# A change to a kernel

A Trainium2 kernel in raw Bass. Each change is traced through the code before it is run; then its result is given, and at the end why.

## The inputs

From the reference program:

~~~python
D_MODEL = 1024
BATCH = 1
SEQ = 1024
DEPTH = 1
DEC_BATCH = 8
DEC_SEQ = 4
PAST_LEN = 256
PAGE_SIZE = 128
N_META = 16
ATT_WIDTH = D_MODEL // 2
POOL_WIDTH = D_MODEL - ATT_WIDTH
N_ATT_HEADS = 4
HEAD_DIM = ATT_WIDTH // N_ATT_HEADS
QK_DIM = HEAD_DIM // 2
ROPE_DIM = QK_DIM // 4
ROPE_THETA = 500000.0
POOL_WINDOWS = (2, 4, 8, 16)
N_POOL_GROUPS = len(POOL_WINDOWS)
POOL_GROUP_DIM = POOL_WIDTH // N_POOL_GROUPS
POOL_STATE = max(POOL_WINDOWS) - 1
IN_WIDTH = 3 * ATT_WIDTH + POOL_WIDTH
N_KEYS = 128
N_EXPERTS = N_KEYS * N_KEYS
PEER_HEADS = 8
PEER_QDIM = 256
PEER_HALF = PEER_QDIM // 2
PEER_TOPK = 16
PEER_BLOCK = 128
Q_BLOCK = 128
EPS = 1e-6
NEG = -1e30
kernel_name = 'hymba_diffattn_pool_peer_step'
_drawn_inputs = setup_inputs
def setup_inputs(seed: int = 0) -> dict:
    key = jax.random.key(seed)
    ks = jax.random.split(key, 26)
    f32 = jnp.float32
    n_pages = PAST_LEN // PAGE_SIZE
    n_pool = (DEC_BATCH * n_pages * 5) // 4
    nrm = lambda k, s, sc: jax.random.normal(k, s, f32) * sc
    gain = lambda k, s: 1.0 + 0.05 * jax.random.normal(k, s, f32)
    perm = jax.random.permutation(ks[5], n_pool)[:DEC_BATCH * n_pages]
    return {
        'x_prompt': nrm(ks[0], (BATCH, SEQ, D_MODEL), 1.0),
        'x_sample': nrm(ks[1], (DEC_BATCH, DEC_SEQ, D_MODEL), 1.0),
        'cache_k': nrm(ks[2], (DEPTH, n_pool, PAGE_SIZE, N_ATT_HEADS, 2 * QK_DIM), 1.0),
        'cache_v': nrm(ks[3], (DEPTH, n_pool, PAGE_SIZE, N_ATT_HEADS, HEAD_DIM), 1.0),
        'state_pool': nrm(ks[4], (DEPTH, DEC_BATCH, POOL_STATE, POOL_WIDTH), 1.0),
        'page_table': perm.reshape(DEC_BATCH, n_pages).astype(jnp.int32),
        'meta_tokens': nrm(ks[6], (N_META, D_MODEL), 1.0),
        'norm1_g': gain(ks[7], (DEPTH, D_MODEL)),
        'w_in': nrm(ks[8], (DEPTH, D_MODEL, IN_WIDTH), D_MODEL ** -0.5),
        'q_norm_g': gain(ks[9], (DEPTH, QK_DIM)),
        'k_norm_g': gain(ks[10], (DEPTH, QK_DIM)),
        'lambda_q1': nrm(ks[11], (DEPTH, QK_DIM), 0.1),
        'lambda_k1': nrm(ks[12], (DEPTH, QK_DIM), 0.1),
        'lambda_q2': nrm(ks[13], (DEPTH, QK_DIM), 0.1),
        'lambda_k2': nrm(ks[14], (DEPTH, QK_DIM), 0.1),
        'subln_g': gain(ks[15], (DEPTH, HEAD_DIM)),
        'w_pool': nrm(ks[16], (DEPTH, N_POOL_GROUPS, POOL_GROUP_DIM, POOL_GROUP_DIM), POOL_GROUP_DIM ** -0.5),
        'b_pool': nrm(ks[17], (DEPTH, N_POOL_GROUPS, POOL_GROUP_DIM), 0.02),
        'pool_scale': gain(ks[18], (DEPTH, POOL_WIDTH)),
        'w_out': nrm(ks[19], (DEPTH, D_MODEL, D_MODEL), D_MODEL ** -0.5),
        'norm2_g': gain(ks[20], (DEPTH, D_MODEL)),
        'w_query': nrm(ks[21], (DEPTH, D_MODEL, PEER_HEADS * PEER_QDIM), D_MODEL ** -0.5),
        'sub_keys': nrm(ks[22], (DEPTH, PEER_HEADS, 2, N_KEYS, PEER_HALF), PEER_HALF ** -0.5),
        'w_u': nrm(ks[23], (DEPTH, N_EXPERTS, D_MODEL), D_MODEL ** -0.5),
        'w_v': nrm(ks[24], (DEPTH, N_EXPERTS, D_MODEL), 0.3),
    }
def setup_inputs(seed=0):
    import zlib
    import numpy as np
    out = dict(_drawn_inputs(seed))
    spreads = {}
    factors = {'b_pool': 3.407}
    for name, (base, spread) in spreads.items():
        noise = np.random.default_rng([zlib.crc32(name.encode()), seed]).standard_normal(out[name].shape)
        drawn = base * np.exp(spread * noise) if base else spread * noise
        out[name] = __import__('jax').numpy.asarray(drawn.astype(out[name].dtype))
    for name, factor in factors.items():
        out[name] = (out[name] * factor).astype(out[name].dtype)
    return out
~~~

## The kernel

This version passes the check below. Parts that the changes do not touch are left out, as marked.

~~~python
import math
from contextlib import ExitStack
import concourse.bass as bass
from concourse import mybir
import numpy as np
F32 = mybir.dt.float32
BF16 = mybir.dt.bfloat16
I32 = mybir.dt.int32
U32 = mybir.dt.uint32
ALU = mybir.AluOpType
ACT = mybir.ActivationFunctionType
AX = mybir.AxisListType
P = 128
D = 1024
DC = D // P
ATT = 512
HEADS = 4
QK = 64
ROPE = QK // 4
HALF = ROPE // 2
INW = 3 * ATT + 512
META = 16
SEQ = 1024
SEQS = 8
NEW = 4
PAST = 256
PAGE = 128
PAGES = PAST // PAGE
TILES = 9
LAST = TILES - 1
TAIL = META + SEQ - LAST * P
ROWS8 = TAIL + SEQS * NEW
KEYS = LAST * P
KTW = KEYS + ROWS8
WINDOWS = (2, 4, 8, 16)
STATE = 15
PH = 8
NK = 128
TOPK = 16
GROUPS = 2 * PH
PICKS = PH * TOPK
NEXP = NK * NK
EPS = 1e-6
NEG = -1e30
LAM_INIT = 0.8 - 0.6 * math.exp(-0.3 * 0)
SLOTS = 5
GRP = 4
SW = PAST + ROWS8
FOLD = 64
ROWSF = FOLD + ROWS8
TOPU = 10
_SHORT = -PICKS % SLOTS
_LONG = (PICKS - _SHORT * (SLOTS - 1)) // SLOTS
SLOT = [s for i in range(_LONG + _SHORT) for s in range(SLOTS - 1 if 10 <= i < 10 + _SHORT else SLOTS)]
USE = [SLOT[:k + 1].count(SLOT[k]) for k in range(PICKS)]
KVBUF = 3
EARLY = 1
def keys_of(t):
    return min(t + 1, LAST) * P
def blocks_of(t):
    return keys_of(t) // P
class Plan:
# ... lines 63 to 74 left out
    gate = top + tops
    promote = gate + 1
    sample0, samplew = project + 6, 20
    sample_out = sample0 + samplew * SEQS // GRP
    residual, x1n_free = 16, 24
    @classmethod
    def head(cls, k, at, h):
        return [i for i, a in enumerate(at) if k == cls.head0 + cls.headw * h + a]
    @classmethod
    def choice(cls, k):
        return [divmod(i, TOPU) for i in range(4 * TOPU) if k == cls.top + i * cls.tops // (4 * TOPU)]
class Counter:
    def __init__(self, eng):
        self.eng, self.count = eng, {}
    def __call__(self, sem, more=1):
        self.count[sem] = self.count.get(sem, 0) + more
        return self.count[sem]
    def settle(self):
        for sem, n in self.count.items():
            self.eng.sem_inc(sem, -n)
        self.count = {}
def build(nc, x, xT, g1T, w_in, gqk, cs, mt, mst, state, w_pool, b_poolT, scaleT, wqT, skT, g2T, g2b, lams,
          rows01, w_out, subT, mask, mext, msam, ktc, vc, pages, wuv, iota,
          y_all, k_all, v_all, p_last, state_old):
    with ExitStack() as ctx:
        def sb(name, n, dt=F32):
            return ctx.enter_context(nc.sbuf_tensor(name, [P, n], dt))
        def pb(name, n):
            return ctx.enter_context(nc.psum_tensor(name, [P, n], F32))
        def sem(name):
            return ctx.enter_context(nc.semaphore(name))
        sam_dram = nc.dram_tensor("sam_dram", [P, ATT], F32).ap()
        qp_dram = nc.dram_tensor("qp_dram", [TILES, P, 1024], F32).ap()
        big1 = sb("big1", 16384)
        big2 = sb("big2", 16384)
        KT = sb("KT", HEADS * KTW)
        V = sb("V", TILES * ATT)
# ... lines 112 to 120 left out
        fold_id = sb("fold_id", ROWS8)
        diag = sb("diag", SLOTS * P)
        idx_n = sb("idx_n", PICKS, I32)
        idx_c = sb("idx_c", PICKS, I32)
        gate_n = sb("gate_n", PICKS)
        gate_c = sb("gate_c", PICKS)
        dots = sb("dots", SLOTS)
        gel = sb("gel", SLOTS)
        amp = sb("amp", SLOTS)
        iota16 = sb("iota16", TOPK)
        sm = sb("sm", P)
# ... lines 132 to 134 left out
        w_out_sb = big1[:, 0:8192].rearrange("p (c n) -> p c n", c=DC)
        ring = [big1[:, 8192 + 2048 * i:8192 + 2048 * (i + 1)] for i in range(4)] + [slot5[:, :]]
        att = maskw
        w_route = big2[:, :].rearrange("p (c n) -> p c n", c=DC)
        KT3 = KT[:, :].rearrange("p (h n) -> p h n", h=HEADS)
        V3 = V[:, :].rearrange("p (t n) -> p t n", t=TILES)
        def part(lo, n):
            return big2[:, lo:lo + n]
# ... lines 143 to 173 left out
        QZ = diag[:, 0:P * (1 + HEADS)]
        AZ = ring[4][:, 0:P * (1 + 3 * HEADS)]
        PT = ring[4][:, P * (1 + 3 * HEADS):2 * D].rearrange("p (k n) -> p k n", k=3)
# ... lines 177 to 182 left out
        def col(i, n=1):
            return sm[:, i:i + n]
# ... lines 185 to 197 left out
        Y = pb("Y", 1024)
        S0 = pb("S0", 1024)
        S1 = pb("S1", 1024)
        T = pb("T", 512)
        O = pb("O", 512)
        S = [S0, S1]
# ... lines 204 to 209 left out
        pe_own, act_own, dve_own, pool_own = sem("pe_own"), sem("act_own"), sem("dve_own"), sem("pool_own")
# ... lines 211 to 270 left out
        kv_free = sem("kv_free")
        kv_in = [sem(f"kv_in{i}") for i in range(KVBUF)]
        sam_in = sem("sam_in")
        sam_min, sam_exp, sam_a = sem("sam_min"), sem("sam_exp"), sem("sam_a")
        sam_store, sam_kept = sem("sam_store"), sem("sam_kept")
        add_free, add_in = sem("add_free"), sem("add_in")
        qz_ready, qz_free = sem("qz_ready"), sem("qz_free")
        pt_ready = sem("pt_ready")
        idx_lo, idx_hi = sem("idx_lo"), sem("idx_hi")
        slot_free = [sem(f"slot_free{s}") for s in range(SLOTS)]
        landed = [sem(f"landed{s}") for s in range(SLOTS)]
        dot_ready = sem("dot_ready")
        diag_ready = sem("diag_ready")
        y_ready = sem("y_ready")
        y_free = sem("y_free")
        y_store = sem("y_store")
        y_stored = sem("y_stored")
        x1n_read = sem("x1n_read")
        gate_ready = sem("gate_ready")
        block = ctx.enter_context(nc.Block())
        def exp_of(c, t):
            return e_first[c] if t == 0 else [e0, e1][c][:, 0:keys_of(t)]
        def bank_of(c, t):
            return S0[:, 512 * c:512 * c + P] if t == 0 else S[c][:, 0:keys_of(t)]
        def tile_rows(t):
            return P if not isinstance(t, int) or t < LAST else ROWS8
        @block.sync
        def _(sp):
            n = Counter(sp)
            def head_load(t, par):
                sp.wait_ge(in_free, n(in_free))
                sp.dma_start(hxT[par], xT[t]).then_inc(xT_in[par], 16)
                sp.dma_start(hx[par], x[t]).then_inc(x_in[par], 16)
                sp.dma_start(hcs[par], cs[t]).then_inc(cs_in[par], 16)
                sp.dma_start(hmt[par], mt[t]).then_inc(mt_in[par], 16)
            def head_store(t, par):
                r = tile_rows(t)
                sp.wait_ge(k_store, n(k_store))
                sp.dma_start(k_all[t][0:r, :], hqk[par][0:r, 512:1024]).then_inc(stored, 16)
                sp.wait_ge(v_store, n(v_store))
                sp.dma_start(v_all[t][0:r, :], V3[0:r, t, :]).then_inc(stored, 16)
                if r < P:
                    sp.dma_start(p_last, hp[par][0:r, :]).then_inc(stored, 16)
                sp.wait_ge(qp_store, n(qp_store, 2))
                sp.dma_start(qp_dram[t], hqp[par]).then_inc(stored, 16)
                sp.wait_ge(stored, n(stored, 64 if r < P else 48))
                sp.sem_inc(qk_free, 1)
            sp.dma_start(hg1, g1T).then_inc(c_pool, 16)
            head_load(0, 0)
            for c in range(DC):
                sp.dma_start(w_in_sb[:, :, c, :], w_in[c].rearrange("p (q n) -> p q n", q=4)).then_inc(c_w_in[c], 16)
                if c == 3:
# ... lines 323 to 325 left out
                    sp.dma_start(g2c, g2T).then_inc(c_dve, 16)
                    sp.dma_start(subc, subT).then_inc(c_dve, 16)
                    sp.dma_start(r01, rows01).then_inc(c_dve, 16)
                    sp.dma_start(emask[:, :], mext).then_inc(c_dve, 16)
                    sp.dma_start(att[:, 0:256], lams).then_inc(c_dve, 16)
                    sp.dma_start(g2w[:, :], g2b).then_inc(c_dve, 16)
                    sp.dma_start(iota16[:, :], iota).then_inc(c_dve, 16)
            sp.dma_start(hwp, w_pool).then_inc(c_pe, 16)
            sp.dma_start(hst[0:SEQS * STATE, :], state).then_inc(c_pe, 16)
            sp.dma_start(hmst[0:SEQS * STATE, :], mst).then_inc(c_pe, 16)
            sp.dma_start(skT_sb, skT).then_inc(c_pe, 16)
            sp.dma_start(pt[0:1, :], pages).then_inc(c_sp, 16)
            sp.dma_start(state_old, state.rearrange("(b j) n -> b j n", b=SEQS)[:, NEW:STATE, :]).then_inc(stored, 16)
            sp.wait_ge(stored, n(stored, 16))
# ... lines 340 to 353 left out
            def a_load(t):
                sp.wait_ge(a_over, n(a_over))
                sp.dma_start(mask_sb, mask[t]).then_inc(mask_in, 16)
                sp.dma_start(qpw[:, :], qp_dram[t]).then_inc(qp_in, 16)
            def x_load(t):
                sp.wait_ge(x1n_free, n(x1n_free))
                sp.dma_start(x1n, x[t]).then_inc(x1_in, 16)
            def sample_load():
                for g in range(SEQS // GRP):
                    sp.dma_start(msam_sb[g], msam[g]).then_inc(sam_in, 16)
                sp.dma_start(sam_q.rearrange("p h n -> p (h n)"), qp_dram[LAST][:, 0:512]).then_inc(sam_in, 16)
                for i in range(2 * SEQS):
# ... lines 366 to 377 left out
            def y_out(t):
                r = tile_rows(t)
                sp.wait_ge(y_store, n(y_store))
                sp.dma_start(y_all[t][0:r, :], (aT if r == P else e0)[0:r, :]).then_inc(stored, 16)
                sp.wait_ge(stored, n(stored, 16))
                sp.sem_inc(y_stored, 1)
            a_load(0)
            x_load(0)
            sp.wait_ge(folded, n(folded))
            sp.dma_start(w_out_sb, w_out.rearrange("(c p) n -> p c n", p=P)).then_inc(wo_in, 16)
            sp.wait_ge(folded, n(folded))
            sample_load()
            a_load(1)
            n.settle()
            with sp.Fori(0, LAST - 1) as t:
                x_load(t + 1)
                a_load(t + 2)
                y_out(t)
                n.settle()
            x_load(LAST)
            sp.wait_ge(add_free, n(add_free))
# ... lines 399 to 402 left out
        def _(pool):
            n = Counter(pool)
            pool.memset(ident[:, :], 0.0).then_inc(pool_own, 1)
            pool.memset(hp[1], 0.0).then_inc(p0_ready, 1)
            pool.wait_ge(pool_own, n(pool_own))
            pool.affine_select(out=ident[:, :], in_=ident[:, :], compare_op=ALU.not_equal, fill=1.0,
                               base=0, pattern=[[-1, P]], channel_multiplier=1).then_inc(pool_own, 1)
            pool.wait_ge(pool_own, n(pool_own))
            pool.memset(fold_id[:, :], 0.0).then_inc(pool_own, 1)
            pool.wait_ge(pool_own, n(pool_own))
            for base in (0, -FOLD):
                pool.affine_select(out=fold_id[:, :], in_=fold_id[:, :], compare_op=ALU.not_equal, fill=1.0,
                                   base=base, pattern=[[-1, ROWS8]], channel_multiplier=1).then_inc(pool_own, 1)
                pool.wait_ge(pool_own, n(pool_own))
            pool.sem_inc(ident_pe, 1)
            pool.sem_inc(ident_act, 1)
            pool.wait_ge(c_pool, n(c_pool, 16))
            n.settle()
            def head(par):
                pool.wait_ge(xT_in[par], n(xT_in[par], 16))
                v = hxT[par].rearrange("p (c n) -> p c n", c=DC)
                pool.tensor_tensor(v, v, hg1.unsqueeze(2).to_broadcast([P, DC, P]), ALU.mult).then_inc(pool_own, 1)
                pool.wait_ge(pool_own, n(pool_own))
                pool.sem_inc(xg_ready, 1)
            with pool.Fori(0, LAST // 2):
                head(0)
                head(1)
                n.settle()
            head(0)
            pool.sem_inc(head_over, 1)
            n.settle()
            def gather(r, steps):
                for k in range(steps):
                    if k == 0:
                        pool.wait_ge(idx_lo, n(idx_lo))
                    if k == PICKS // 2:
                        pool.wait_ge(idx_hi, n(idx_hi))
                    pool.wait_ge(slot_free[SLOT[k]], n(slot_free[SLOT[k]]))
                    pool.indirect_dma_start(ring[SLOT[k]][0:r, :], None, wuv,
                                            bass.IndirectOffsetOnAxis(ap=idx_c[0:r, k:k + 1], axis=0)
                                            ).then_inc(landed[SLOT[k]], 16)
                n.settle()
            with pool.Fori(0, LAST):
                gather(P, PICKS)
            gather(ROWSF, PICKS // 2)
        @block.tensor
        def _(pe):
            n = Counter(pe)
            def head(par, first=False, last=False):
                pe.wait_ge(xg_ready, n(xg_ready))
                if first:
                    pe.wait_ge(z_free, n(z_free, 4))
                    for c in range(DC):
                        pe.wait_ge(c_w_in[c], n(c_w_in[c], 16))
                        for q in range(4):
                            mm = pe.matmul(zbank[q], hxT[par][:, c * P:(c + 1) * P], w_in_sb[:, q, c, :],
                                           start=(c == 0), stop=(c == DC - 1), skip_group_check=True)
                            if c == DC - 1:
                                mm.then_inc(z_ready, 1)
                else:
                    for q in range(4):
                        pe.wait_ge(z_free, n(z_free))
# ... lines 465 to 484 left out
                for g in range(4):
                    s = slice(g * P, (g + 1) * P)
                    pe.matmul(dTp[:, s], hp[par][:, s], hmt[par][:, s], start=True, stop=False)
                    mm = pe.matmul(dTp[:, s], hp[1 - par][:, s], hmt[par][:, 512 + g * P:512 + (g + 1) * P],
                                   start=False, stop=not last)
# ... lines 490 to 509 left out
            def fold(j):
                if j % 4 == 0:
                    pe.wait_ge(wq_in[j // 4], n(wq_in[j // 4], 16))
                pe.wait_ge(fold_free, n(fold_free))
                for c in range(DC):
                    mm = pe.matmul(fold_bank[j % 2][:, c * P:(c + 1) * P], wqT_sb[:, j, c * P:(c + 1) * P],
                                   skT_sb[:, j, :], start=True, stop=True)
                mm.then_inc(fold_ready, 1)
# ... lines 518 to 588 left out
            def sample_flip():
                pe.wait_ge(sam_a, n(sam_a))
                pe.wait_ge(t_free, n(t_free))
                pe.transpose(T[:, 0:P], Ps[:, 0:P], ident[:, :])
                pe.transpose(T[:, P:2 * P], Ps[:, P:2 * P], ident[:, :])
                pe.transpose(T[0:ROWS8, 2 * P:3 * P], Ps[:, 2 * P:SW], ident[:, :]).then_inc(t_ready, 1)
# ... lines 595 to 610 left out
            def flip_att():
                pe.wait_ge(att_ready, n(att_ready))
                pe.wait_ge(t_free, n(t_free))
                for h in range(HEADS):
                    mm = pe.transpose(T[:, h * P:(h + 1) * P], att[:, h * P:(h + 1) * P], ident[:, :])
                mm.then_inc(t_ready, 1)
            def project(u):
                c, m = divmod(u, 2)
                if u == 0:
                    pe.wait_ge(t_evac, n(t_evac))
                    pe.wait_ge(s_free, n(s_free))
                lhs = aT[:, c * P:(c + 1) * P] if c < HEADS else pyT[:, c - HEADS, :]
                mm = pe.matmul(S0[:, m * 512:(m + 1) * 512], lhs, w_out_sb[:, c, m * 512:(m + 1) * 512],
                               start=(c == 0), stop=(c == DC - 1), skip_group_check=True)
                if u == 2 * DC - 1:
                    mm.then_inc(proj_ready, 1)
            def flip_x1(m):
                if m == 0:
                    pe.wait_ge(x1_ready, n(x1_ready))
                pe.wait_ge(t_free, n(t_free))
                for i in range(4):
                    b = 4 * m + i
                    mm = pe.transpose(T[:, i * P:(i + 1) * P], x1n[:, b * P:(b + 1) * P], ident[:, :])
                mm.then_inc(t_ready, 1)
            def route(u):
                q, c = divmod(u, DC)
                if u == 0:
                    pe.wait_ge(t_evac, n(t_evac, 2))
                    pe.wait_ge(s_free, n(s_free))
                mm = pe.matmul(route_bank[q], aT[:, c * P:(c + 1) * P], w_route[:, c, q * 512:(q + 1) * 512],
                               start=(c == 0), stop=(c == DC - 1), skip_group_check=True)
                if c == DC - 1:
                    mm.then_inc(route_ready, 1)
            def a_part(k, t):
                at = Plan
                for h in range(HEADS):
                    for u in at.head(k, at.scores, h):
                        scores_of(h, u, t)
                    for m in at.head(k, at.flip, h):
                        flip(m, t)
                    for u in at.head(k, at.values, h):
                        values(h, u, t)
                if t == 0 and k == at.project:
                    pe.wait_ge(wo_ready, n(wo_ready))
                if t == 0 and k == at.route:
                    pe.wait_ge(route_w, n(route_w))
                if t == 0:
                    for g in range(SEQS // GRP):
                        s = at.sample0 + at.samplew * g
                        for i in range(GRP):
                            if k == s + 2 * i + 1:
                                sample_scores(GRP * g + i)
                            if k == s + 12 + 2 * i + 1:
                                sample_values(GRP * g + i)
                        if k == s + 10:
                            sample_flip()
                if k == at.flip_att:
                    flip_att()
                if at.project <= k < at.project + 2 * DC:
                    project(k - at.project)
                for m in range(2):
                    if k == at.flip_x1[m]:
                        flip_x1(m)
                if at.route <= k < at.route + 4 * DC:
                    route(k - at.route)
            def g_step(k, r, steps):
                s = SLOT[k]
                w = P if r == P else ROWS8
                if k == 0:
                    pe.wait_ge(y_free, n(y_free))
                pe.wait_ge(diag_ready, n(diag_ready))
                for m in range(2):
                    mm = pe.matmul(Y[0:w, m * 512:(m + 1) * 512], diag[0:r, s * P:s * P + w],
                                   ring[s][0:r, D + m * 512:D + (m + 1) * 512],
                                   start=(k == 0), stop=(k == steps - 1), skip_group_check=True)
                mm.then_inc(slot_free[s] if k < steps - 1 else y_ready, 1)
                if k == Plan.residual:
                    for m in range(2):
                        mm = pe.matmul(Y[0:w, m * 512:(m + 1) * 512], ident[:, 0:w], x1n[:, m * 512:(m + 1) * 512],
                                       start=False, stop=False, skip_group_check=True)
                    mm.then_inc(x1n_read, 1)
            for j in range(GROUPS):
                fold(j)
                for k in range(3 * j, 3 * j + 3):
                    a_part(k, 0)
            for k in range(3 * GROUPS, PICKS):
                a_part(k, 0)
            for t in range(LAST):
                for k in range(PICKS):
                    g_step(k, P, PICKS)
                    a_part(k, t + 1)
            for k in range(PICKS // 2):
                g_step(k, ROWSF, PICKS // 2)
        @block.scalar
        def _(act):
            n = Counter(act)
            act.sem_inc(z_free, 4)
            act.sem_inc(qTp_free, 1)
            act.sem_inc(t_free, 1)
            act.sem_inc(o_free, 1)
            act.wait_ge(eps_ready, n(eps_ready))
            n.settle()
            def head(par, t):
                act.wait_ge(x_in[par], n(x_in[par], 16))
# ... lines 715 to 740 left out
                act.activation(hdT, dTp, ACT.Copy).then_inc(dT_ready, 1)
            with act.Fori(0, LAST // 2) as j:
                head(0, 2 * j)
                head(1, 2 * j + 1)
# ... lines 745 to 752 left out
            def exps(c, t):
                last = t == LAST
                act.wait_ge(nm_ready, n(nm_ready))
                e = exp_of(c, t)
                act.activation(e, e, ACT.Exp, scale=-1.0, bias=nm[:, c:c + 1],
                               accum_out=sums[:, c:c + 1]).then_inc(act_own, 1)
                if last:
                    act.activation([ex0, ex1][c], [ex0, ex1][c], ACT.Exp, scale=-1.0, bias=nm[:, c:c + 1],
                                   accum_out=sums[:, 2 + c:3 + c]).then_inc(act_own, 1)
                act.wait_ge(act_own, n(act_own, 2 if last else 1))
                if c == 1:
                    act.sem_inc(exp_ready, 1)
            def evac(dst, src):
                act.wait_ge(t_ready, n(t_ready))
                act.activation(dst, src, ACT.Copy).then_inc(act_own, 1)
                act.wait_ge(act_own, n(act_own))
                act.sem_inc(t_free, 1)
                act.sem_inc(t_evac, 1)
# ... lines 771 to 823 left out
                        act.activation(work[:, q * 512:(q + 1) * 512], route_bank[q], ACT.Copy, scale=r2)\
                            .then_inc(act_own, 1)
                        act.wait_ge(act_own, n(act_own))
                        act.sem_inc(sc_ready, 1)
                        if q == 3:
                            act.sem_inc(s_free, 1)
                if k == at.gate + 1:
                    act.wait_ge(gexp_in, n(gexp_in))
                    act.activation(gate_n[:, :], gate_n[:, :], ACT.Exp).then_inc(gexp_out, 1)
            def g_step(k, r):
                s = SLOT[k]
                w = P if r == P else ROWS8
                act.wait_ge(dot_ready, n(dot_ready))
                act.activation(gel[0:r, s:s + 1], dots[0:r, s:s + 1], ACT.Gelu).then_inc(act_own, 1)
                act.wait_ge(act_own, n(act_own))
                if k == 0:
                    act.wait_ge(gate_ready, n(gate_ready))
                    act.activation(gate_c[:, :], gate_n[:, :], ACT.Copy).then_inc(act_own, 1)
                    act.wait_ge(act_own, n(act_own))
                    if r < P:
                        act.activation(gate_c[FOLD:ROWSF, 0:PICKS // 2], gate_n[0:ROWS8, PICKS // 2:], ACT.Copy)\
                            .then_inc(act_own, 1)
                        act.wait_ge(act_own, n(act_own))
                act.activation(amp[0:r, s:s + 1], gel[0:r, s:s + 1], ACT.Copy, scale=gate_c[0:r, k:k + 1])\
                    .then_inc(act_own, 1)
                act.wait_ge(act_own, n(act_own))
                act.activation(diag[0:r, s * P:s * P + w], (ident if r == P else fold_id)[0:r, 0:w], ACT.Copy,
                               scale=amp[0:r, s:s + 1]).then_inc(diag_ready, 1)
            for k in range(PICKS):
                a_part(k, 0)
            for t in range(LAST):
                for k in range(PICKS):
                    g_step(k, P)
                    a_part(k, t + 1)
            for k in range(PICKS // 2):
                g_step(k, ROWSF)
        @block.vector
        def _(dve):
            n = Counter(dve)
            dve.memset(eps, EPS).then_inc(dve_own, 1)
            dve.wait_ge(dve_own, n(dve_own))
            dve.sem_inc(eps_ready, 1)
            dve.sem_inc(in_free, 2)
            dve.sem_inc(qk_free, 2)
            dve.sem_inc(kTp_free, 1)
            dve.sem_inc(py_free, 1)
            dve.sem_inc(s_free, 1)
            dve.sem_inc(kv_free, KVBUF)
            dve.sem_inc(y_stored, 1)
            dve.sem_inc(slot_free[0], 1)
            dve.sem_inc(slot_free[1], 1)
            dve.sem_inc(x1n_free, 1)
            dve.wait_ge(c_dve, n(c_dve, 10 * 16))
            for i in range(2):
                dve.tensor_tensor_reduce(out=att[:, i * 128:i * 128 + QK], in0=att[:, i * 128:i * 128 + QK],
                                         in1=att[:, i * 128 + QK:(i + 1) * 128], scale=1.0, scalar=0.0,
                                         op0=ALU.mult, op1=ALU.add, accum_out=lamt[:, i:i + 1]).then_inc(dve_own, 1)
                dve.wait_ge(dve_own, n(dve_own))
            dve.sem_inc(lam_ready, 1)
            dve.sem_inc(a_over, 1)
            n.settle()
            def head(par, t):
                dve.wait_ge(sq_ready, n(sq_ready))
# ... lines 887 to 937 left out
            dve.wait_ge(dve_own, n(dve_own))
            dve.tensor_scalar(coef[:, 1:2], lamt[:, 0:1], -LAM_INIT, None, ALU.add).then_inc(dve_own, 1)
            dve.wait_ge(dve_own, n(dve_own))
            dve.memset(coef[:, 0:1], 1.0).then_inc(dve_own, 1)
# ... lines 942 to 946 left out
            def fold(j):
                dve.wait_ge(fold_ready, n(fold_ready))
                dve.tensor_tensor(w_route[:, :, j * P:(j + 1) * P],
                                  fold_bank[j % 2][:, :].rearrange("p (c n) -> p c n", c=DC),
                                  g2c.unsqueeze(2).to_broadcast([P, DC, P]), ALU.mult).then_inc(dve_own, 1)
                dve.wait_ge(dve_own, n(dve_own))
                dve.sem_inc(fold_free, 1)
                if j % (GROUPS // 2) == GROUPS // 2 - 1:
                    dve.sem_inc(folded, 1)
            def scale_w_out():
                dve.sem_inc(route_w, 1)
                dve.wait_ge(wo_in, n(wo_in, 16))
                for c in range(HEADS):
                    dve.tensor_scalar(w_out_sb[:, c, :], w_out_sb[:, c, :], subc, 1.0 - LAM_INIT, ALU.mult, ALU.mult)\
                        .then_inc(dve_own, 1)
                dve.wait_ge(dve_own, n(dve_own, HEADS))
                dve.sem_inc(wo_ready, 1)
# ... lines 964 to 987 left out
            def combine(part, t):
                last, e0, e1 = t == LAST, exp_of(0, t), exp_of(1, t)
                if part == 0:
# ... lines 991 to 995 left out
                    dve.wait_ge(dve_own, n(dve_own))
                    dve.tensor_tensor(rc, rc, coef[:, 2:4] if last else coef[:, 0:2], ALU.mult).then_inc(dve_own, 1)
                    dve.wait_ge(dve_own, n(dve_own))
                    dve.tensor_scalar(e1, e1, rc[:, 1:2], None, ALU.mult).then_inc(dve_own, 1)
                    if last:
                        dve.tensor_scalar(ex1, ex1, rc[:, 1:2], None, ALU.mult).then_inc(dve_own, 1)
                    dve.wait_ge(dve_own, n(dve_own, 2 if last else 1))
                else:
                    dve.scalar_tensor_tensor(e0, e0, rc[:, 0:1], e1, ALU.mult, ALU.add).then_inc(dve_own, 1)
                    if last:
                        dve.scalar_tensor_tensor(ex0, ex0, rc[:, 0:1], ex1, ALU.mult, ALU.add).then_inc(dve_own, 1)
                    dve.wait_ge(dve_own, n(dve_own, 2 if last else 1))
                    dve.sem_inc(a_ready, 1)
            def sample(k, g, s):
# ... lines 1010 to 1033 left out
                if k == s + 10:
# ... lines 1035 to 1038 left out
                    dve.wait_ge(dve_own, n(dve_own))
                    dve.tensor_scalar(Ps, Ps, src, None, ALU.mult).then_inc(sam_a, 1)
                for i in range(GRP):
                    b = GRP * g + i
                    if k == s + 12 + 2 * i:
                        if i == 0:
                            dve.wait_ge(pt_ready, n(pt_ready))
                        else:
                            dve.wait_ge(qz_free, n(qz_free))
                            dve.sem_inc(kv_free, 1)
                        for kind in range(PAGES + 1):
                            r = slice(0, P if kind < PAGES else ROWS8)
                            src4 = PT[r, kind, i * 32:(i + 1) * 32].rearrange("p (h n) -> p h n", h=HEADS)
                            to = AZ[r, P + P * HEADS * kind:P + P * HEADS * (kind + 1)]\
# ... lines 1053 to 1057 left out
                if k == s + 19:
                    dve.wait_ge(qz_free, n(qz_free))
                    dve.sem_inc(kv_free, 1)
            def sample_out():
                dve.tensor_copy(sam_o, sam_y).then_inc(dve_own, 1)
                dve.wait_ge(dve_own, n(dve_own))
                dve.sem_inc(sam_store, 1)
                dve.sem_inc(y_free, 1)
                for s in range(2, SLOTS):
                    dve.sem_inc(slot_free[s], 1)
            def top16(values, indices, source, which, lo):
                m = len(which)
                for g in which:
                    dve.max(values[:, g, lo:lo + 8], source[:, g, :]).then_inc(dve_own, 1)
                dve.wait_ge(dve_own, n(dve_own, m))
                for g in which:
                    dve.max_index(indices[:, g, lo:lo + 8], values[:, g, lo:lo + 8], source[:, g, :])\
                        .then_inc(dve_own, 1)
                dve.wait_ge(dve_own, n(dve_own, m))
                if lo == 0:
                    for g in which:
                        dve.match_replace(source[:, g, :], values[:, g, lo:lo + 8], source[:, g, :], -3e38)\
                            .then_inc(dve_own, 1)
                    dve.wait_ge(dve_own, n(dve_own, m))
# ... lines 1082 to 1096 left out
            def top_part(q, u):
# ... lines 1098 to 1116 left out
                if u == 8:
                    tp = qpw[:, 896:1024].bitcast(U32)[:, ks]
                    tmp = idx_n[:, ks].bitcast(U32)
                    for op, by, to in ((ALU.logical_shift_right, 4, posa), (ALU.bitwise_and, TOPK - 1, posb)):
                        dve.tensor_scalar(tmp, tp, by, None, op).then_inc(dve_own, 1)
                        dve.wait_ge(dve_own, n(dve_own))
                        dve.tensor_copy(to[:, ks], tmp).then_inc(dve_own, 1)
# ... lines 1124 to 1132 left out
            def a_part(k, t):
# ... lines 1134 to 1185 left out
                if k == at.gate + 2:
# ... lines 1187 to 1194 left out
                    dve.sem_inc(a_over, 1)
            def promote_lo(last=False):
                half = slice(0, PICKS // 2)
                dve.tensor_copy(idx_c[:, half], idx_n[:, half]).then_inc(dve_own, 1)
                dve.wait_ge(dve_own, n(dve_own))
                if last:
                    dve.tensor_copy(idx_c[FOLD:ROWSF, half], idx_n[0:ROWS8, PICKS // 2:]).then_inc(dve_own, 1)
                    dve.wait_ge(dve_own, n(dve_own))
                dve.sem_inc(idx_lo, 1)
            def promote(last=False):
                if not last:
                    dve.tensor_copy(idx_c[:, PICKS // 2:], idx_n[:, PICKS // 2:]).then_inc(dve_own, 1)
                    dve.wait_ge(dve_own, n(dve_own))
                    dve.sem_inc(idx_hi, 1)
                dve.scalar_tensor_tensor(h2c[:, :], x1n, r2, g2w[:, :], ALU.mult, ALU.mult).then_inc(dve_own, 1)
                dve.wait_ge(dve_own, n(dve_own))
                if last:
                    dve.tensor_copy(h2c[FOLD:ROWSF, :], h2c[0:ROWS8, :]).then_inc(dve_own, 1)
                    dve.wait_ge(dve_own, n(dve_own))
                dve.sem_inc(gate_ready, 1)
            def g_step(t, k, r):
                s = SLOT[k]
                dve.wait_ge(landed[s], t * (16 * SLOT.count(s)) + 16 * USE[k])
                dot = dve.tensor_tensor_reduce(out=ring[s][0:r, 0:D], in0=ring[s][0:r, 0:D], in1=h2c[0:r, :],
                                               scale=1.0, scalar=0.0, op0=ALU.mult, op1=ALU.add,
                                               accum_out=dots[0:r, s:s + 1])
                if k < PICKS - 1:
                    dot.then_inc(dot_ready, 1)
                else:
                    dot.then_inc(dve_own, 1)
                    dve.wait_ge(dve_own, n(dve_own))
                    dve.sem_inc(dot_ready, 1)
            def finish(r, last_slot):
                dve.wait_ge(y_ready, n(y_ready))
                dve.sem_inc(slot_free[last_slot], 1)
                dve.tensor_copy((aT if r == P else e0)[0:r, :], Y[0:r, :]).then_inc(dve_own, 1)
                dve.wait_ge(dve_own, n(dve_own))
                dve.sem_inc(y_free, 1)
                dve.sem_inc(y_store, 1)
            def g_rest(t, last):
                for k in range(EARLY, PICKS):
                    g_step(t, k, P)
                    if k == Plan.x1n_free:
                        dve.wait_ge(x1n_read, n(x1n_read))
                        dve.sem_inc(x1n_free, 1)
                    a_part(k, t + 1)
                    if k == Plan.promote:
                        promote_lo(last)
            def turn(t, last):
                promote(last)
                for k in range(EARLY):
                    g_step(t, k, ROWSF if last else P)
                finish(P, SLOT[PICKS - 1])
            for j in range(GROUPS):
                fold(j)
                for k in range(3 * j, 3 * j + 3):
                    a_part(k, 0)
            scale_w_out()
            for k in range(3 * GROUPS, PICKS):
                a_part(k, 0)
                if k == Plan.promote:
                    promote_lo()
            dve.wait_ge(sam_kept, n(sam_kept))
            promote()
            for k in range(EARLY):
                g_step(0, k, P)
            for t in range(LAST):
                g_rest(t, t == LAST - 1)
                turn(t + 1, t == LAST - 1)
            for k in range(EARLY, PICKS // 2):
                g_step(LAST, k, ROWSF)
            finish(ROWS8, SLOT[PICKS // 2 - 1])
def rotary_table():
    pos = np.zeros(TILES * P)
    pos[:META + SEQ] = np.arange(META + SEQ)
    pos[META + SEQ:LAST * P + ROWS8] = PAST + np.arange(SEQS * NEW) % NEW
    inv = (np.float32(500000.0) ** (-np.arange(0, ROPE, 2, dtype=np.float32) / ROPE)).astype(np.float32)
    ang = (pos.astype(np.float32)[:, None] * inv[None, :]).astype(np.float64)
    return np.concatenate([np.cos(ang), np.sin(ang)], 1).astype(np.float32).reshape(TILES, P, ROPE)
def pool_tables():
    cur = np.zeros((TILES, P, 2, 4, P), np.float32)
    old = np.zeros((SEQS, STATE, 4, P), np.float32)
    for g, w in enumerate(WINDOWS):
        for t in range(TILES):
            for p in range(P if t < LAST else TAIL):
                pos = t * P + p
                for q in range(max(0, pos - w + 1), pos + 1):
                    cur[t, q % P, 0 if q // P == t else 1, g, p] += np.float32(1.0) / np.float32(min(pos + 1, w))
                cur[t, p, 0, g, p] -= 1
        for b in range(SEQS):
            for s in range(NEW):
                p = TAIL + NEW * b + s
                for q in range(s - w + 1, s + 1):
                    if q >= 0:
                        cur[LAST, TAIL + NEW * b + q, 0, g, p] += 1.0 / w
                    else:
                        old[b, STATE + q, g, p] += 1.0 / w
                cur[LAST, p, 0, g, p] -= 1
    return cur.reshape(TILES, P, 1024), old.reshape(SEQS * STATE, 512)
def masks(bf16):
    full = np.full((TILES, P, KEYS), NEG, np.float32)
    for t in range(TILES):
        for p in range(P):
            full[t, p, :t * P + p + 1] = 0
    extra = np.full((P, ROWS8), NEG, np.float32)
    for p in range(TAIL):
        extra[p, :p + 1] = 0
# ... lines 1302 to 1309 left out
def kernel(x_prompt, x_sample, cache_k, cache_v, state_pool, page_table, meta_tokens, norm1_g, w_in,
# ... lines 1311 to 1314 left out
    from concourse.bass_utils import run_bass_kernel_spmd
    a = {k: np.asarray(v) for k, v in dict(
        x_prompt=x_prompt, x_sample=x_sample, cache_k=cache_k, cache_v=cache_v, state_pool=state_pool,
        page_table=page_table, meta_tokens=meta_tokens, norm1_g=norm1_g, w_in=w_in, q_norm_g=q_norm_g,
        k_norm_g=k_norm_g, lambda_q1=lambda_q1, lambda_k1=lambda_k1, lambda_q2=lambda_q2,
        lambda_k2=lambda_k2, subln_g=subln_g, w_pool=w_pool, b_pool=b_pool, pool_scale=pool_scale,
        w_out=w_out, norm2_g=norm2_g, w_query=w_query, sub_keys=sub_keys, w_u=w_u, w_v=w_v).items()}
    def wide(row):
        return np.broadcast_to(row.reshape(1, -1), (P, row.size))
    x = np.zeros((TILES * P, D), np.float32)
    x[:META] = a["meta_tokens"]
    x[META:META + SEQ] = a["x_prompt"][0]
    x[META + SEQ:LAST * P + ROWS8] = a["x_sample"].reshape(-1, D)
    x = x.reshape(TILES, P, D)
    mt, mst = pool_tables()
    mask, mext, msam = masks(ml_dtypes.bfloat16)
    rows01 = np.zeros((P, 3), np.float32)
    rows01[:TAIL, 0] = 1
    comp = np.arange(P) // NEW % 2
    rows01[:, 1], rows01[:, 2] = comp == 0, comp == 1
    n_pool = a["cache_k"].shape[1]
    ins = dict(
# ... lines 1337 to 1340 left out
        gqk=np.concatenate([wide(np.tile(a["q_norm_g"], 8)), wide(np.tile(a["k_norm_g"], 8))], 1),
# ... lines 1342 to 1345 left out
        wqT=a["w_query"][0].T.reshape(GROUPS, P, D),
        skT=a["sub_keys"][0].reshape(GROUPS, NK, P).transpose(2, 0, 1),
        g2T=a["norm2_g"].reshape(DC, P).T, g2b=wide(a["norm2_g"]),
        lams=np.concatenate([wide(a[k]) for k in ("lambda_q1", "lambda_k1", "lambda_q2", "lambda_k2")], 1),
        rows01=rows01, w_out=a["w_out"][0], subT=a["subln_g"].reshape(P, 1),
        mask=mask, mext=mext, msam=msam,
        ktc=a["cache_k"][0].transpose(0, 3, 2, 1).reshape(n_pool, P, HEADS * PAGE),
        vc=a["cache_v"][0].reshape(n_pool, PAGE, HEADS * P),
        pages=a["page_table"].reshape(1, -1),
        wuv=np.concatenate([a["w_u"][0], a["w_v"][0]], 1),
        iota=wide(np.arange(TOPK, dtype=np.float32)),
    )
    outs = dict(y_all=(TILES, P, D), k_all=(TILES, P, 512), v_all=(TILES, P, 512), p_last=(ROWS8, 512),
                state_old=(SEQS, STATE - NEW, 512))
    nc = bacc.Bacc("TRN2", target_bir_lowering=False, num_devices=1)
    args, arrays = [], {}
    for name, v in ins.items():
        arrays["in_" + name] = v = np.ascontiguousarray(v)
        args.append(nc.dram_tensor("in_" + name, v.shape, mybir.dt.from_np(v.dtype), kind="ExternalInput").ap())
    for name, shape in outs.items():
        args.append(nc.dram_tensor("out_" + name, shape, F32, kind="ExternalOutput").ap())
# ... lines 1367 to 1371 left out
    return (y[META:n_p].reshape(1, SEQ, D), y[n_p:n_all].reshape(SEQS, NEW, D),
            k[:n_p].reshape(1, 1, n_p, HEADS, P), v[:n_p].reshape(1, 1, n_p, HEADS, P),
            p_new[TAIL - STATE:TAIL].reshape(1, 1, STATE, 512),
            k[n_p:n_all].reshape(1, SEQS, NEW, HEADS, P), v[n_p:n_all].reshape(1, SEQS, NEW, HEADS, P),
            np.concatenate([res["out_state_old"], p_new[TAIL:].reshape(SEQS, NEW, 512)], 1)[None])
~~~

## The check

Each version is built for the chip and then run in the instruction-level simulator with its race detector on. The run must end, and the outputs must be finite and agree with the reference within bounds. A version can fail by a data race, a semaphore race, a deadlock, NaN or inf, wrong values, a read of memory that it has not written, or a refusal by the build. The simulator fills memory that was never written with NaN and refuses most reads of bytes that still belong to an earlier tile.

## Change 1, to the kernel above

~~~diff
--- before.py
+++ after.py
@@ -94,7 +94,7 @@
             self.eng.sem_inc(sem, -n)
         self.count = {}
 def build(nc, x, xT, g1T, w_in, gqk, cs, mt, mst, state, w_pool, b_poolT, scaleT, wqT, skT, g2T, g2b, lams,
-          rows01, w_out, subT, mask, mext, msam, ktc, vc, pages, wuv, iota,
+          rows01, w_out, subT, mask, mext, msam, ktc, vc, pages, wu, wv, iota,
           y_all, k_all, v_all, p_last, state_old):
     with ExitStack() as ctx:
         def sb(name, n, dt=F32):
@@ -277,8 +277,10 @@
         qz_ready, qz_free = sem("qz_ready"), sem("qz_free")
         pt_ready = sem("pt_ready")
         idx_lo, idx_hi = sem("idx_lo"), sem("idx_hi")
-        slot_free = [sem(f"slot_free{s}") for s in range(SLOTS)]
-        landed = [sem(f"landed{s}") for s in range(SLOTS)]
+        u_free = [sem(f"u_free{s}") for s in range(SLOTS)]
+        v_free = [sem(f"v_free{s}") for s in range(SLOTS)]
+        u_landed = [sem(f"u_landed{s}") for s in range(SLOTS)]
+        v_landed = [sem(f"v_landed{s}") for s in range(SLOTS)]
         dot_ready = sem("dot_ready")
         diag_ready = sem("diag_ready")
         y_ready = sem("y_ready")
@@ -432,15 +434,23 @@
             pool.sem_inc(head_over, 1)
             n.settle()
             def gather(r, steps):
-                for k in range(steps):
+                for k in range(steps + 1):
                     if k == 0:
                         pool.wait_ge(idx_lo, n(idx_lo))
-                    if k == PICKS // 2:
+                    if k == PICKS // 2 and k < steps:
                         pool.wait_ge(idx_hi, n(idx_hi))
-                    pool.wait_ge(slot_free[SLOT[k]], n(slot_free[SLOT[k]]))
-                    pool.indirect_dma_start(ring[SLOT[k]][0:r, :], None, wuv,
-                                            bass.IndirectOffsetOnAxis(ap=idx_c[0:r, k:k + 1], axis=0)
-                                            ).then_inc(landed[SLOT[k]], 16)
+                    if k < steps:
+                        s = SLOT[k]
+                        pool.wait_ge(u_free[s], n(u_free[s]))
+                        pool.indirect_dma_start(ring[s][0:r, 0:D], None, wu,
+                                                bass.IndirectOffsetOnAxis(ap=idx_c[0:r, k:k + 1], axis=0)
+                                                ).then_inc(u_landed[s], 16)
+                    if k > 0:
+                        s = SLOT[k - 1]
+                        pool.wait_ge(v_free[s], n(v_free[s]))
+                        pool.indirect_dma_start(ring[s][0:r, D:2 * D], None, wv,
+                                                bass.IndirectOffsetOnAxis(ap=idx_c[0:r, k - 1:k], axis=0)
+                                                ).then_inc(v_landed[s], 16)
                 n.settle()
             with pool.Fori(0, LAST):
                 gather(P, PICKS)
@@ -673,17 +683,18 @@
                         flip_x1(m)
                 if at.route <= k < at.route + 4 * DC:
                     route(k - at.route)
-            def g_step(k, r, steps):
+            def g_step(t, k, r, steps):
                 s = SLOT[k]
                 w = P if r == P else ROWS8
                 if k == 0:
                     pe.wait_ge(y_free, n(y_free))
+                pe.wait_ge(v_landed[s], t * (16 * SLOT.count(s)) + 16 * USE[k])
                 pe.wait_ge(diag_ready, n(diag_ready))
                 for m in range(2):
                     mm = pe.matmul(Y[0:w, m * 512:(m + 1) * 512], diag[0:r, s * P:s * P + w],
                                    ring[s][0:r, D + m * 512:D + (m + 1) * 512],
                                    start=(k == 0), stop=(k == steps - 1), skip_group_check=True)
-                mm.then_inc(slot_free[s] if k < steps - 1 else y_ready, 1)
+                mm.then_inc(v_free[s] if k < steps - 1 else y_ready, 1)
                 if k == Plan.residual:
                     for m in range(2):
                         mm = pe.matmul(Y[0:w, m * 512:(m + 1) * 512], ident[:, 0:w], x1n[:, m * 512:(m + 1) * 512],
@@ -697,10 +708,10 @@
                 a_part(k, 0)
             for t in range(LAST):
                 for k in range(PICKS):
-                    g_step(k, P, PICKS)
+                    g_step(t, k, P, PICKS)
                     a_part(k, t + 1)
             for k in range(PICKS // 2):
-                g_step(k, ROWSF, PICKS // 2)
+                g_step(LAST, k, ROWSF, PICKS // 2)
         @block.scalar
         def _(act):
             n = Counter(act)
@@ -870,8 +881,9 @@
             dve.sem_inc(s_free, 1)
             dve.sem_inc(kv_free, KVBUF)
             dve.sem_inc(y_stored, 1)
-            dve.sem_inc(slot_free[0], 1)
-            dve.sem_inc(slot_free[1], 1)
+            for s in range(2):
+                dve.sem_inc(u_free[s], 1)
+                dve.sem_inc(v_free[s], 1)
             dve.sem_inc(x1n_free, 1)
             dve.wait_ge(c_dve, n(c_dve, 10 * 16))
             for i in range(2):
@@ -1064,7 +1076,8 @@
                 dve.sem_inc(sam_store, 1)
                 dve.sem_inc(y_free, 1)
                 for s in range(2, SLOTS):
-                    dve.sem_inc(slot_free[s], 1)
+                    dve.sem_inc(u_free[s], 1)
+                    dve.sem_inc(v_free[s], 1)
             def top16(values, indices, source, which, lo):
                 m = len(which)
                 for g in which:
@@ -1201,7 +1214,10 @@
                     dve.tensor_copy(idx_c[FOLD:ROWSF, half], idx_n[0:ROWS8, PICKS // 2:]).then_inc(dve_own, 1)
                     dve.wait_ge(dve_own, n(dve_own))
                 dve.sem_inc(idx_lo, 1)
-            def promote(last=False):
+            def promote(t, last=False):
+                if t > 0:
+                    s = SLOT[PICKS - 1]
+                    dve.wait_ge(v_landed[s], t * 16 * SLOT.count(s))
                 if not last:
                     dve.tensor_copy(idx_c[:, PICKS // 2:], idx_n[:, PICKS // 2:]).then_inc(dve_own, 1)
                     dve.wait_ge(dve_own, n(dve_own))
@@ -1214,19 +1230,18 @@
                 dve.sem_inc(gate_ready, 1)
             def g_step(t, k, r):
                 s = SLOT[k]
-                dve.wait_ge(landed[s], t * (16 * SLOT.count(s)) + 16 * USE[k])
+                dve.wait_ge(u_landed[s], t * (16 * SLOT.count(s)) + 16 * USE[k])
                 dot = dve.tensor_tensor_reduce(out=ring[s][0:r, 0:D], in0=ring[s][0:r, 0:D], in1=h2c[0:r, :],
                                                scale=1.0, scalar=0.0, op0=ALU.mult, op1=ALU.add,
                                                accum_out=dots[0:r, s:s + 1])
-                if k < PICKS - 1:
-                    dot.then_inc(dot_ready, 1)
-                else:
-                    dot.then_inc(dve_own, 1)
-                    dve.wait_ge(dve_own, n(dve_own))
-                    dve.sem_inc(dot_ready, 1)
+                dot.then_inc(dve_own, 1)
+                dve.wait_ge(dve_own, n(dve_own))
+                dve.sem_inc(dot_ready, 1)
+                if t < LAST or k < PICKS // 2:
+                    dve.sem_inc(u_free[s], 1)
             def finish(r, last_slot):
                 dve.wait_ge(y_ready, n(y_ready))
-                dve.sem_inc(slot_free[last_slot], 1)
+                dve.sem_inc(v_free[last_slot], 1)
                 dve.tensor_copy((aT if r == P else e0)[0:r, :], Y[0:r, :]).then_inc(dve_own, 1)
                 dve.wait_ge(dve_own, n(dve_own))
                 dve.sem_inc(y_free, 1)
@@ -1241,7 +1256,7 @@
                     if k == Plan.promote:
                         promote_lo(last)
             def turn(t, last):
-                promote(last)
+                promote(t, last)
                 for k in range(EARLY):
                     g_step(t, k, ROWSF if last else P)
                 finish(P, SLOT[PICKS - 1])
@@ -1255,7 +1270,7 @@
                 if k == Plan.promote:
                     promote_lo()
             dve.wait_ge(sam_kept, n(sam_kept))
-            promote()
+            promote(0)
             for k in range(EARLY):
                 g_step(0, k, P)
             for t in range(LAST):
@@ -1352,7 +1367,8 @@
         ktc=a["cache_k"][0].transpose(0, 3, 2, 1).reshape(n_pool, P, HEADS * PAGE),
         vc=a["cache_v"][0].reshape(n_pool, PAGE, HEADS * P),
         pages=a["page_table"].reshape(1, -1),
-        wuv=np.concatenate([a["w_u"][0], a["w_v"][0]], 1),
+        wu=a["w_u"][0],
+        wv=a["w_v"][0],
         iota=wide(np.arange(TOPK, dtype=np.float32)),
     )
     outs = dict(y_all=(TILES, P, D), k_all=(TILES, P, 512), v_all=(TILES, P, 512), p_last=(ROWS8, 512),
~~~

### Trace

1. The diff, hunk by hunk.
 - `build` arguments and `ins`: `wuv` [16384, 2048] becomes `wu` and `wv`, each [16384, 1024].
 - Semaphores: `slot_free` and `landed` become `u_free`, `v_free`, `u_landed`, `v_landed`, five of each.
 - `gather`: per pick, one DMA into `ring[s][:, 0:D]`, and one pick later another into `ring[s][:, D:2D]`. Both read `idx_c`.
 - PE `g_step`: takes `t`, waits on `v_landed[s]`, increments `v_free[s]`.
 - DVE start and `sample_out`: both free semaphores get their seeds.
 - `promote`: takes `t`, waits on `v_landed` of the last slot.
 - DVE `g_step`: waits on `u_landed`, increments `u_free[s]` right after the dot.
 - `finish`: increments `v_free[last_slot]`.

2. Slot arithmetic. `_SHORT = -128 % 5 = 2` and `_LONG = (128 - 8) // 5 = 24`. Rounds 0 to 9 cover picks 0..49, the two short rounds cover 50..53 and 54..57, and the rest run from 58 in fives. `SLOT[127]` is (127-58)%5 = 4, so slot 4 has 24 uses and the others have 26. `SLOT[63]` is 0. In a five-slot stretch, picks k and k+5 share a slot. Those two picks share `ring[s]`, and also `dots[:, s]`, `gel[:, s]`, `amp[:, s]` and `diag[:, s*P:...]`.

3. Operands. `wu` and `wv` rows are 1024 fp32 and the destinations are 1024 columns wide. Both tables come from the same arrays as the two halves of `wuv`, and the offset is the row number. Pool issues both indirect DMAs, the engine that the Trainium skill's page "DMA: Bandwidth & Descriptors" gives for indirect ones. The contents are right.

4. Does the pool order deadlock? Trip k=0 issues u(0). Trip 1 issues u(1), v(0). Trip 2 needs `u_free[2]`, seeded by `sample_out`, which does not wait on a g_step in its printed lines. Trip 5 needs a second `u_free[0]`, given by DVE after dot(0), which of this tile's gathers needs only u(0). It then issues v(4) under `v_free[4]`'s seed. Trip 6 issues u(6) after dot(1), then v(5), which needs PE step 0; PE step 0 needs v(0), already issued in trip 1. Trip 128 issues only v(127), which needs PE step 122. The last tile has trips 0..64; at k=64 `k < steps` is false, so `idx_hi` is not awaited and v(63) goes out. No cycle appears.

5. Counts. `v_landed[4]` at tile t, pick 127: t*384 + 384. `promote(t+1)` waits (t+1)*384, the same value. For slot 4 PE does not increment `v_free` at pick 127, and `finish` supplies that one. For the last tile `finish` supplies slot 0. `u_free` gets one per dot, since `t < LAST or k < PICKS // 2` holds on every call. The counts agree.

6. Is the ring itself safe? The u half is overwritten by u(k+5) after `dve_own` has confirmed dot(k). The v half is overwritten after PE step k by `v_free`. Both halves are ordered.

7. What else did the removed wait protect? Formerly the gather for pick k+5 waited on `slot_free[s]`, which PE raised after its matmul of pick k. That matmul waited on `diag_ready`, after ACT had read `dots[:, s]` and written `diag`. So `landed[s]` told DVE that ACT and PE had both finished with slot s at pick k. Now `u_free[s]` is raised by DVE itself directly after dot(k), so u(k+5) can land with no word from ACT or PE about pick k.

8. Does something else on the pool queue restore that order? Before u(k+5), the pool has passed the waits of trip k+4, the last of which is `v_free` for pick k+3. That is raised by PE step k-2 (same slot, five earlier). So u(k+5) landing implies PE has done step k-2 only, and ACT has done step k-2. Steps k-1 and k of ACT and PE are unordered with it.

9. Test on `dots` in the last tile, where the DVE loop `for k in range(EARLY, PICKS // 2): g_step(LAST, k, ROWSF)` has no `a_part` between steps. Take k=20, slot 0. DVE dot(20) writes `dots[0:r, 0:1]`, raises `dot_ready` and `u_free[0]`. Pool issues u(25) once PE step 18 has released v(23). DVE waits `u_landed[0]` and dot(25) writes `dots[0:r, 0:1]`. ACT's `act.activation(gel[0:r, s:s + 1], dots[0:r, s:s + 1], ACT.Gelu)` for pick 20 waits only for `dot_ready`, and DVE waits for nothing from ACT after it. The read of pick 20 and the write of pick 25 have no order. This is a write-after-read race, on printed lines.

10. Test on `diag`. ACT step 25 writes `diag[0:r, 0:w]` after `dot_ready` for 25 and its own `act_own`. PE step 20 reads `diag[0:r, 0:w]` after `v_landed[0]` and `diag_ready`. ACT's `g_step` waits for no PE semaphore, and by step 8 `dot_ready` for 25 carries PE progress only up to step 18. So the matmul of pick 20 is unordered with the overwrite five picks later. PE now also waits for the later v gather, so it can lag behind ACT. In the earlier tiles the same pair exists; `a_part`, partly left out, might order some steps there, but the last tile has none.

11. `idx_c` at `promote`. DVE waits for v(127) in slot 4 only. v(123)..v(126) lie in other slots, and their completion is not awaited by DVE before `idx_c[:, PICKS // 2:]` is rewritten. The Trainium skill ("DMA: Bandwidth & Descriptors") says that completion is not ordered between DMAs. Whether the offsets are read at issue on the pool or later is not stated there, so this is a possible second fault. For `promote_lo` the suspicion closes if `Plan.promote`, whose value is not shown, is late in the tile: v(68) needs PE step 63, and later u gathers follow it on the pool.

12. Weighing. There is no deadlock, the operands are legal and the ring halves are ordered. The unordered pairs on `dots` (DVE against ACT) and `diag` (ACT against PE) follow from printed waits alone, whatever the timing, and a race detector that follows semaphores should report one of them. If timing went badly it would also give wrong values, but the detector should speak first. The `idx_c` case ranks below. The forecast is a data race.

Verdict before the run: it fails with a data race (chance of passing: 5 in 100).

### Result

The version failed with a data race.

~~~text
RaceCondition: Single-core race (core 0)
WRITE(dots) without proper synchronization with prior op READ(dots) which is Activation instruction #113, but this WRITE is only synchronized with Activation instructions through #112.
Prior Instruction I-9074 : ACT Activation wait:S[dot_ready]>=1 out=[dt.float32@gel_set:[[5, 128], [1, 1]]] in=[dt.float32@dots_set:[[5, 128], [1, 1]], 0, 1, 0] func=ActivationFunctionType.Gelu  update:S[act_own]++1
Current Instruction I-17393 : DVE TENSOR_TENSOR_REDUCE wait:S[u_landed0]>=32 out=[dt.float32@big1_set+8192:[[16384, 128], [1, 1024]], dt.float32@dots_set:[[5, 128], [1, 1]]] in=[dt.float32@big1_set+8192:[[16384, 128], [1, 1024]], dt.float32@h2c_set:[[1024, 128], [1, 1024]], 0, 1] isa_opcode=174 verify=True op_name=TENSOR_TENSOR_REDUCE rd1_en=True subdim=0 shape=CustomDveShape.TTSS imm2=0.0 row=1 perf_max=0 stateful=False 
~~~

## Trying a fix

Step 9 found it; here it falls in tile 0. I-9074 (`dot_ready` >= 1) reads `dots` column 0 for pick 0; I-17393 (`u_landed0` >= 32) writes it for pick 5, knowing ACT through #112, not #113. The patch also mends step 10's `diag` and makes step 11's `promote` wait for every slot.

~~~diff
--- before.py
+++ after.py
@@ -842,5 +842,5 @@
                     act.wait_ge(gexp_in, n(gexp_in))
                     act.activation(gate_n[:, :], gate_n[:, :], ACT.Exp).then_inc(gexp_out, 1)
-            def g_step(k, r):
+            def g_step(t, k, r):
                 s = SLOT[k]
                 w = P if r == P else ROWS8
@@ -848,4 +848,5 @@
                 act.activation(gel[0:r, s:s + 1], dots[0:r, s:s + 1], ACT.Gelu).then_inc(act_own, 1)
                 act.wait_ge(act_own, n(act_own))
+                act.sem_inc(u_free[s], 1)
                 if k == 0:
                     act.wait_ge(gate_ready, n(gate_ready))
@@ -859,4 +860,5 @@
                     .then_inc(act_own, 1)
                 act.wait_ge(act_own, n(act_own))
+                act.wait_ge(v_landed[s], t * (16 * SLOT.count(s)) + 16 * USE[k])
                 act.activation(diag[0:r, s * P:s * P + w], (ident if r == P else fold_id)[0:r, 0:w], ACT.Copy,
                                scale=amp[0:r, s:s + 1]).then_inc(diag_ready, 1)
@@ -865,8 +867,8 @@
             for t in range(LAST):
                 for k in range(PICKS):
-                    g_step(k, P)
+                    g_step(t, k, P)
                     a_part(k, t + 1)
             for k in range(PICKS // 2):
-                g_step(k, ROWSF)
+                g_step(LAST, k, ROWSF)
         @block.vector
         def _(dve):
@@ -1217,6 +1219,6 @@
             def promote(t, last=False):
                 if t > 0:
-                    s = SLOT[PICKS - 1]
-                    dve.wait_ge(v_landed[s], t * 16 * SLOT.count(s))
+                    for s in range(SLOTS):
+                        dve.wait_ge(v_landed[s], t * 16 * SLOT.count(s))
                 if not last:
                     dve.tensor_copy(idx_c[:, PICKS // 2:], idx_n[:, PICKS // 2:]).then_inc(dve_own, 1)
@@ -1238,6 +1240,4 @@
                 dve.wait_ge(dve_own, n(dve_own))
                 dve.sem_inc(dot_ready, 1)
-                if t < LAST or k < PICKS // 2:
-                    dve.sem_inc(u_free[s], 1)
             def finish(r, last_slot):
                 dve.wait_ge(y_ready, n(y_ready))
~~~

`u_free` now follows the confirmed Gelu, so `u_landed` orders the next `dots` write after that read. `v_landed` for pick k+5 implies PE's matmul of pick k, so `diag` is free. ACT now waits on v(k), issued in trip k+1 after u(k+1), which needs only older ACT and PE steps. Counts stay one per pick. The left-out lines and a second hidden ordering remain the risk; passing is likely. Chance of passing: 85 in 100.

The patched version passed the check.

The pass bears out the `dots` repair: `u_free` now follows ACT's read. The `diag` and `promote` hunks were not tested alone, nor was anything run on a chip. The `diag` wait orders more than needed: it gives up building `diag` while v(k) is in flight, and makes PE's own `v_landed` wait redundant. Moving `u_free` also holds the slot's next u gather behind ACT's Gelu, although the u half itself is free after the dot. "Needs only older ACT and PE steps" is false: `idx_lo`, `idx_hi`, the seeds and `finish`'s `v_free` come from DVE. The last pick of a tile also has no u(k+1); its trip issues only v(k).

## Why change 1 failed

The rule comes from the message and the code: a write must be ordered behind the other engine's earlier read. Before the change, `slot_free[s]`, which PE raised after a matmul behind `diag_ready`, carried ACT's read back to DVE. A chip could give wrong values as well: the Trainium skill ("Trainium Architecture — The Big Picture") calls unsynchronised concurrent access to the same memory a real hazard. If ACT lags, it reads a later pick's dot (not run).

The trace in hindsight. The forecast was right, and steps 7 to 9 decided it. Step 9 worked the last tile, where no `a_part` stands between the dots. The run failed already in the first tile, on the same pair of lines, so the `a_part` calls between those dots did not order them either. Step 10's `diag` race follows from the printed waits, but no message named it; the patched version guards it. For step 11, the patched `promote` waits for the last v gather of each slot. Earlier ones in a slot are covered, since PE waits for `v_landed` before it raises the `v_free` that the next one needs. No message showed that this was needed. `promote_lo` is unchanged and still rests on the unprinted value of `Plan.promote`.

To carry over. When one free semaphore is split so that part of a slot is released earlier, list every buffer (here `dots` and `diag`) that the old release also covered, and find what now orders each reader before the next write.
